# A change to a kernel

A Trainium2 kernel in raw Bass. Each change is traced through the code before it is run; then its result is given, and at the end why.

## The inputs

From the reference program:

~~~python
D_MODEL = 1024
BATCH = 1
SEQ = 512
DEPTH = 2
DEC_BATCH = 8
DEC_SEQ = 16
PAST_LEN = 512
CHUNK = 64
QBLOCK = 128
N_A = DEPTH // 2
N_B = DEPTH - N_A
H_A = 4
DK_A = D_MODEL // 2 // H_A
DV_A = D_MODEL // H_A
KD_A = H_A * DK_A
VD_A = H_A * DV_A
GATE_RANK = 16
GATE_TAU = 16.0
IN_A = 2 * KD_A + 2 * VD_A + GATE_RANK
H_B = 8
NOPE = 128
ROPE = 64
V_B = D_MODEL // H_B
VD_B = H_B * V_B
Q_LORA = 384
KV_LORA = 256
IN_B = Q_LORA + VD_B
ROPE_BASE = 10000.0
EPS = 1e-6
kernel_name = "yoco_gla_mla_streaming_step"
_drawn_inputs = setup_inputs
def setup_inputs(seed: int = 0) -> dict:
    key = jax.random.key(seed)
    ks = jax.random.split(key, 24)
    f32 = jnp.float32
    def w(k, shape, fan_in):
        return jax.random.normal(k, shape, f32) * (fan_in ** -0.5)
    def g(k, shape):
        return 1.0 + 0.05 * jax.random.normal(k, shape, f32)
    return {
        "x_prompt": jax.random.normal(ks[0], (BATCH, SEQ, D_MODEL), f32),
        "x_sample": jax.random.normal(ks[1], (DEC_BATCH, DEC_SEQ, D_MODEL), f32),
        "state_gla": jax.random.normal(ks[2], (N_A, DEC_BATCH, H_A, DK_A, DV_A), f32),
        "cache_ckv": jax.random.normal(ks[3], (DEC_BATCH, PAST_LEN, KV_LORA), f32),
        "cache_krope": jax.random.normal(ks[4], (DEC_BATCH, PAST_LEN, ROPE), f32),
        "a_norm_pre": g(ks[5], (N_A, D_MODEL)),
        "a_w_in": w(ks[6], (N_A, D_MODEL, IN_A), D_MODEL),
        "a_w_gate2": w(ks[7], (N_A, GATE_RANK, KD_A), GATE_RANK),
        "a_b_gate": 0.1 * jax.random.normal(ks[8], (N_A, KD_A), f32),
        "a_head_norm": g(ks[9], (N_A, VD_A)),
        "a_w_out": w(ks[10], (N_A, VD_A, D_MODEL), VD_A),
        "a_norm_post": g(ks[11], (N_A, D_MODEL)),
        "kv_norm": g(ks[12], (D_MODEL,)),
        "kv_w_down": w(ks[13], (D_MODEL, KV_LORA + ROPE), D_MODEL),
        "kv_latent_norm": g(ks[14], (KV_LORA,)),
        "kv_w_uk": w(ks[15], (KV_LORA, H_B * NOPE), KV_LORA),
        "kv_w_uv": w(ks[16], (KV_LORA, VD_B), KV_LORA),
        "b_norm_pre": g(ks[17], (N_B, D_MODEL)),
        "b_w_in": w(ks[18], (N_B, D_MODEL, IN_B), D_MODEL),
        "b_q_norm": g(ks[19], (N_B, Q_LORA)),
        "b_w_uq": w(ks[20], (N_B, Q_LORA, H_B * (NOPE + ROPE)), Q_LORA),
        "b_w_out": w(ks[21], (N_B, VD_B, D_MODEL), VD_B),
        "b_norm_post": g(ks[22], (N_B, D_MODEL)),
    }
def setup_inputs(seed=0):
    import zlib
    import numpy as np
    out = dict(_drawn_inputs(seed))
    spreads = {}
    factors = {}
    for name, (base, spread) in spreads.items():
        noise = np.random.default_rng([zlib.crc32(name.encode()), seed]).standard_normal(out[name].shape)
        drawn = base * np.exp(spread * noise) if base else spread * noise
        out[name] = __import__('jax').numpy.asarray(drawn.astype(out[name].dtype))
    for name, factor in factors.items():
        out[name] = (out[name] * factor).astype(out[name].dtype)
    return out
~~~

## The kernel

This version passes the check below. Parts that the changes do not touch are left out, as marked.

~~~python
import concourse.bass as bass
from concourse import mybir
from contextlib import ExitStack
P = 128
D = 1024
KD = D // P
SEQ = 512
SB, SL = 8, 16
PAST = 512
NP = SEQ // P
NT = NP + 1
TOK = NT * P
HALF = TOK // 2
HA, DK, DV = 4, 128, 256
RANK = 16
HB, NOPE, ROPE, VB = 8, 128, 64, 128
RH = ROPE // 2
QL, KL = 384, 256
KQ, KC = QL // P, KL // P
EPS = 1e-6
NEG = -float(2 ** 120)
# ... lines 22 to 27 stand in the diff
Z_ORDER = (0, HA, 2, 3, 1)
EARLY_GATE = 2
EARLY_TILES = 3
def columns(sizes):
    out, at = {}, 0
# ... lines 33 to 38 left out
def slabs():
# ... lines 40 to 56 left out
    gb = {("gb", s): halves("b_w_in", QL + s * 256, "b_norm_pre") for s in range(4)}
# ... lines 58 to 69 left out
SLABS = slabs()
# ... lines 71 to 74 left out
PITCH = {name: 2 * VG if name == "v0g" else PIECE for name in SLABS}
# ... lines 76 to 83 left out
def slabs_before():
    held, out = {}, {}
    for name in SLABS:
        out[name] = list(dict.fromkeys(held[at] for at in sorted(halves_of(name)) if at in held))
        held.update((at, name) for at in halves_of(name))
    return out
BEFORE = slabs_before()
def steps():
    out = []
    def load(name):
        out.extend(("piece", name, j) for j in range(len(SLABS[name])))
# ... lines 95 to 108 left out
    for h in range(HA):
        last = h + 1 == HA
        if h:
            out += [("e", h)] + [("qp", h)] * (h > 1) + [("q", h), ("k", h), ("qlo", h), ("klo", h)]
            load(("g", h))
            out += [("v", h), ("kT", h), ("vs", h)]
        out += [("sc", h)]
        if not h:
# ... lines 117 to 124 stand in the diff
            out += [("gl", t) for t in range(EARLY_GATE, NT - 1)] + [("oT", 0), ("gl", NT - 1)]
            out += [("oT", t) for t in range(1, NT)]
            load(("wo", "A", 1))
        else:
            load(("v", h + 1))
            out += [("o", h), ("lds", h + 1)]
    project_out(out, load, "A")
    latent_layer(out, load)
    project_out(out, load, "B")
    return out
def project_out(out, load, ph):
# ... lines 136 to 140 left out
    else:
        out += [("so",), ("soh",)]
        load(("wo", ph, 2))
        out += [("y", ph, 1), ("ys", ph, 0)]
        load(("wo", ph, 3))
        out += [("ys", ph, 1), ("y", ph, 2), ("ys", ph, 2), ("sum", ph)]
    if ph == "B":
        for t in range(NT):
            out += [("yt", ph, t), ("r", ph, t), ("oy", t)]
        return
# ... lines 151 to 160 stand in the diff
            out += [("lc", t - 4)]
def latent_layer(out, load):
    out += [("lcn",)]
    load("kq")
    out += [("qa",), ("qas",)]
    load(("gb", 3))
    out += [("kq",), ("kqs",), ("cn",), ("och",), ("qs",)]
    load(("gb", 2))
# ... lines 169 to 186 left out
def prompt_heads(out, load):
    for h in range(-1, HB):
        if h >= 0:
            out += [("T", h, 0), ("T", h, 1)]
        if h + 1 < HB:
            out += [("S", h + 1, 0), ("S", h + 1, 1), ("N", h + 1, 0), ("N", h + 1, 1)]
        else:
            out += [("ct", 2), ("cr", 2), ("cs", 0), ("ss", 1)]
# ... lines 195 to 214 stand in the diff
            out += [("cs", b + 1)]
        if b + 2 < SB:
            out += [("ss", b + 2)]
        if b > SB - 3:
            out += [("y0", b - SB + 2)]
# ... lines 220 to 231 stand in the diff
    "och": ("sp",), "y0": ("pe", "act", "dve"), "oy": ("sp",), "keep": ("sp",), "ldk": ("sp",), "yt": ("pe", "act", "dve"), "sum": ("pool",), "xk": ("act", "dve"), "xn": ("act",), "vx": ("pe",), "rq": ("pool",), "rr": ("pool",), "plo": ("dve",), "g0x": ("act", "dve"), "gw": ("act", "dve"),
    "gf": ("dve",), "gfh": ("act",), "vo": ("act",), "gfl": ("dve",), "vg": ("act", "dve"), "glT": ("pe", "act"), "g0": ("pe", "act", "dve"), "em": ("act",), "xT": ("pe", "act", "dve"),
    "z": ("pe", "dve", "act"), "ln": ("act",), "lg": ("dve",), "lgh": ("act", "dve"), "qp": ("pe",), "rs": ("act",), "c": ("pe", "act"), "e": ("act",),
# ... lines 235 to 245 stand in the diff
    "cr": ("sp", "act", "pool"), "ss": ("pe", "dve", "act"), "cs": ("sp", "act", "pool"),
# ... lines 247 to 252 stand in the diff
        return ("pe", "act")
    if step in APART:
        return ("sp", "act")
    if step[0] == "g0" and step[1] < EARLY_TILES:
        return ("pe",)
    if step[0] == "piece" and not any(w[5] for w in SLABS[step[1]][step[2]]):
        return ("sp", "act", "dve")
    return PARTS[step[0]]
# ... lines 261 to 284 stand in the diff
    at = {e: {} for e in ("pe", "act", "dve", "pool")}
    for s in STEPS:
        for e in at.keys() & set(parts(s)):
# ... lines 288 to 290 left out
def read_out(step):
    if step == ("qp", 1):
        return "act", *step
    if step[0] == "g0" and step[1] < EARLY_TILES:
        return "dve", "g0x", step[1]
    if step[0] in ("qp", "z"):
        return "dve", {"qp": "q", "z": "lg"}[step[0]], *step[1:]
    if step == ("c", 0):
        return "act", "e", 0
    return LAST_READER[step[0]], *step
# ... lines 301 to 308 stand in the diff
        one = s[0] in ONE_BANK
        if s in FIRST_BANKS:
            mine = list(FIRST_BANKS[s])
            numbers[s] = mine
            earlier[s] = list(dict.fromkeys(held[m] for m in mine if m in held))
            held.update((m, s) for m in mine)
            continue
        at += 0 if one else at % 2
        mine = [(at + i) % NBANK for i in range(1 if one else 2)]
        numbers[s], at = mine, at + len(mine)
        earlier[s] = list(dict.fromkeys(held[m] for m in mine if m in held))
        held.update((m, s) for m in mine)
# ... lines 321 to 343 left out
NSTAT = max(b for _, b in STAT.values())
# ... lines 345 to 347 left out
def program(nc, dram, outs):
    fp32, fp32r = mybir.dt.float32, mybir.dt.float32r
    ALU, ACT, AX = mybir.AluOpType, mybir.ActivationFunctionType, mybir.AxisListType
    MUL, ADD, SUB = ALU.mult, ALU.add, ALU.subtract
    (y_prompt, y_sample, st_prompt, st_sample, ckv_prompt, krope_prompt, ckv_sample, krope_sample) = outs
    kept = nc.dram_tensor("kept_rows", (P, NT, D), fp32, kind="Internal").ap()
    w_dram = {n: dram[n].rearrange("(k p) n -> p k n", p=P) for n in
              ("kv_w_down", "kv_w_uk", "kv_w_uv")}
    for n in ("a_w_in", "a_w_out", "b_w_in", "b_w_uq", "b_w_out"):
        w_dram[n] = dram[n][0].rearrange("(k p) n -> p k n", p=P)
    w_dram["w_ukT"] = dram["w_ukT"]
    w_dram["v0g"] = dram["v0g"]
    uq_rope = w_dram["b_w_uq"].rearrange("p k (h n) -> p k h n", n=NOPE + ROPE)
    ctx = ExitStack()
    with ctx:
        def sem(name):
            return ctx.enter_context(nc.semaphore(name))
        place = [-(-nc.sbuf_base // 64) * 64]
        def sb(name, shape, dt=fp32):
            size = 2 if dt == mybir.dt.bfloat16 else 4
            for n in shape[1:]:
                size *= n
            at = place[0]
            place[0] += -(-size // 32) * 32
            assert place[0] <= nc.sbuf_usable_end, (name, place[0], nc.sbuf_usable_end)
            return nc.alloc_sbuf_tensor_at(name, shape, dt, offset=at)
# ... lines 374 to 381 left out
        stage = [sb(f"stage{i}", [P, PIECE]) for i in range(NSTAGE)]
# ... lines 383 to 393 left out
        stat2 = sb("stat2", [P, NSTAT])
        junk = sb("junk", [P, D], mybir.dt.bfloat16)
        rows_at = place[0]
        rows = sb("rows", [P, NT, D])
        gate_at = place[0]
        gate3 = sb("gate3", [P, HA * DK], fp32r)
        place[0] = rows_at
        x_raw = sb("x_raw", [P, KD, TOK])
        place[0] = gate_at + 4 * HA * DK
# ... lines 403 to 408 left out
        Ep, Em = sb("Ep", [P, TOK]), sb("Em", [P, TOK])
# ... lines 410 to 412 left out
        qT, kT = pair("qT", [P, TOK]), pair("kT", [P, TOK])
# ... lines 414 to 416 left out
        scT_end, place[0] = place[0], kt_at
        kt = sb("kt", [P, TOK])
        place[0] = scT_end
        st_in = sb("st_in", [P, NP, DV])
        st = pair("st", [P, NP, DV])
        st_s = sb("st_s", [P, SB, DV])
# ... lines 423 to 428 left out
        place[0] = z_at
# ... lines 430 to 433 left out
        place[0] = z_at
        x_nat = sb("x_nat", [P, NT, D])
        assert place[0] <= lg_at
        place[0] = lg_at
# ... lines 438 to 440 left out
        place[0] = phase_at
        qS_at = place[0]
        x1 = sb("x1", [P, NT, D])
        qlT_at = place[0]
# ... lines 445 to 453 left out
        krn = sb("krn", [P, NT, ROPE])
        thb = sb("thb", [P, TOK])
        flat_rows = rows[:, :, :].rearrange("p t d -> p (t d)")
        qln = flat_rows[:, 0:NT * QL].rearrange("p (t n) -> p t n", n=QL)
        gateT = flat_rows.rearrange("p (h n) -> p h n", n=TOK)
        place[0] = rows_at
        oT_lo = sb("oT_lo", [P, HB, TOK], fp32r)
# ... lines 461 to 466 stand in the diff
        qS_s = sb("qS_s", [P, SB, HB, SL], fp32r)
        place[0] = qS_s_at
        oS_s = sb("oS_s", [P, HB, P], fp32r)
        place[0] = temp_at
        qrn, rtmp = [sb(f"qrn{i}", [P, HB * ROPE]) for i in range(2)], sb("rtmp", [P, HB * ROPE])
        place[0] = temp_at
# ... lines 473 to 475 left out
        place[0] = temp_at
        spT = pair("spT", [P, TOK])
        place[0] = prob_at
        sprob.append(sb("sprob1", [P, NT, P]))
        place[0] = gate_at
# ... lines 481 to 488 left out
        def put(at, name, shape, dt=fp32):
# ... lines 490 to 498 left out
        place[0] = lat_gain_at
        ctxn = sb("ctxn", [P, KL])
        place[0] = gate_at
        xB = sb("xB", [P, NT, D])
        assert place[0] <= block_at[3]
        place[0] = block_at[4]
# ... lines 505 to 528 left out
        def values_to(g, i, t):
            return vN[:, 4:HB, i, t, :] if g == 0 else vN[:, 0:4, i, t, :]
        def by_stream(x, h):
            return x.rearrange("p k b (h n) -> p k b h n", n=SL)[:, :, :, h, :]
        def S1(name, src=None, t=None):
            a, b = STAT[name]
            src = stat if src is None else src
            return src[:, a:b] if t is None else src[:, a + t:a + t + 1]
        done = {"pe": sem("tensor_done"), "act": sem("scalar_done"), "dve": sem("vector_done"), "pool": sem("gpsimd_done")}
# ... lines 538 to 544 stand in the diff
        def after(eng, who, *step):
            eng.wait_ge(done[who], AT[who][step])
# ... lines 547 to 550 left out
        def before_bank(eng, step):
            for old in BANK_BEFORE[step]:
                after(eng, *read_out(old))
            return banks(step)
        def weights(name):
            at = HALF_AT[name] * PIECE
            return [x[:, at:] for x in slab[SLAB_AT[name]]]
        def value(h):
            return vN[:, (h + 4) % HB, :, :, :]
        def spot(n, i):
            _kind, name, j = STAGED[n]
            _w, k0, k1, _c0, cols, _g = SLABS[name][j][i]
# ... lines 563 to 573 stand in the diff
        def used(name, j):
            return sum((w[2] - w[1]) * w[4] for w in SLABS[name][j])
        block = ctx.enter_context(nc.Block())
        @block.sync
# ... lines 578 to 585 stand in the diff
                    source = {"ct": "ckvT", "cr": "kropeT", "cs": "cache_ckv"}[step[0]]
# ... lines 587 to 596 stand in the diff
                    to = spot(n, i)
                    if w == "uq_rope":
# ... lines 599 to 607 stand in the diff
            sp.dma_start(gain["a_norm_pre"][:, :], dram["a_norm_pre"]).then_inc(first_gain_in, 16)
            load_stage(0)
# ... lines 610 to 613 left out
            for n in FIRST_WEIGHTS:
# ... lines 615 to 618 left out
            load_stage(NEXT_WEIGHTS)
# ... lines 620 to 624 left out
            for step in STEPS:
                if "sp" not in parts(step):
# ... lines 627 to 634 stand in the diff
                elif kind == "lds":
                    h = step[1]
                    if h == 0:
                        sp.dma_start(post[:, :], dram["a_norm_post"].to_broadcast([P, D])).then_inc(post_in, 16)
# ... lines 639 to 641 left out
                    else:
                        after(sp, "pe", "c", HA - 1)
# ... lines 644 to 657 stand in the diff
                elif kind == "keep":
                    t = step[1]
                    after(sp, "dve", "r", "A", t)
                    sp.dma_start(kept[:, t, :], x1[:, t, :]).then_inc(kept_out, 16)
                elif kind == "ldk":
                    after(sp, "pe", "sv", SB - 1)
                    sp.wait_ge(kept_out, 16 * NT)
                    sp.dma_start(xB[:, :, :], kept).then_inc(rest_in, 16)
                elif kind == "och":
# ... lines 667 to 669 left out
                    sp.dma_start(post[:, :], dram["b_norm_post"].to_broadcast([P, D])).then_inc(post_in, 16)
# ... lines 671 to 684 left out
        def _(pool):
            own = [0]
            def link(ins):
                own[0] += 1
                ins.then_inc(pool_own, 1)
                pool.wait_ge(pool_own, own[0])
# ... lines 691 to 698 left out
            link(pool.memset(minus_half[:, :], -0.5))
            link(pool.memset(raw(gl3[:, :, :]), 0.0))
            for c in (RANK, 32 + RANK):
                pool.memset(raw(gl3[:, :, c:c + 1]), 1.0).then_inc(ones_set, 1)
            for step in STEPS:
                if "pool" not in parts(step):
                    continue
                kind = step[0]
# ... lines 707 to 713 stand in the diff
                            last = pool.tensor_tensor(spot(n, i), spot(n, i), over(gain[g][:, k0:k1], cols), MUL)
                elif kind == "rq":
                    pool.wait_ge(done["act"], AT["act"][("xn", NT - 1)])
                    r = S1(("r",), stat2)
                    link(pool.tensor_scalar(r, S1(("x",)), 1.0 / D, EPS, MUL, ADD))
                    last = pool.tensor_tensor(r, r, minus_half[:, 0:NT], ALU.pow)
                elif kind == "rr":
                    r, rr = S1(("r",), stat2), S1(("rr",), stat2)
# ... lines 722 to 738 left out
                elif kind == "r":
                    _, ph, t = step
# ... lines 741 to 777 left out
        def _(act):
            def copy(out, in_):
                return act.activation(out, in_, ACT.Copy)
# ... lines 781 to 783 left out
            for step in STEPS:
                if "act" not in parts(step):
                    continue
                kind = step[0]
                who = parts(step)[parts(step).index("act") - 1] if parts(step)[0] != "act" else None
                if who and who != "sp":
                    after(act, who, *step)
                bank, row = banks(step) if step in BANK_NO else (None, None)
                if kind == "piece":
# ... lines 793 to 805 stand in the diff
                    last = act.activation(hat[0][:, k, :], x_raw[:, k, :], ACT.Copy, scale=gain["a_norm_pre"][:, k:k + 1])
# ... lines 807 to 810 left out
                elif kind == "gw":
                    act.wait_ge(gate_in, 16)
                    last = copy(gate3[:, :], gate_raw[:, :])
# ... lines 814 to 838 left out
                elif kind == "c":
                    h = step[1]
                    for a, (t, m) in enumerate(C_TILES):
                        v = bank[:, a, 0:m * (P + 2)].rearrange("p (t n) -> p t n", n=P + 2)
                        copy(cumT[:, h, t * P:(t + m) * P].rearrange("p (t n) -> p t n", n=P), v[:, :, 0:P])
                        last = act.activation(decay[:, h, t:t + m].unsqueeze(2), v[:, :, P:P + 1], ACT.Exp)
                elif kind == "e":
# ... lines 846 to 852 stand in the diff
                        for a, (t, m) in enumerate(C_TILES):
                            v = first_cum(a, m)
                            act.activation(Ep[:, t * P:(t + m) * P].rearrange("p (t n) -> p t n", n=P), v[:, :, 0:P], ACT.Exp)
# ... lines 856 to 896 left out
                elif kind == "gts":
                    after(act, "dve", "k", step[1])
                    last = act.activation(Em[:, 0:DV], bank[:, 0, 0:DV], ACT.Tanh, scale=S1(("rh",), stat2, NP))
                elif kind == "U":
                    last = copy(st[0][:, 1:, :], st_in[:, 1:, :])
                elif kind == "o":
                    for t in range(NP):
# ... lines 904 to 909 stand in the diff
                        last = act.activation(junk[:, i * 256:(i + 1) * 256], row[:, i * 256:(i + 1) * 256], ACT.Square, accum_out=S1(("y", ph, t), t=s))
                elif kind == "y0":
                    last = act.activation(junk[:, 0:256], bank[:, 0, 0:256], ACT.Square, accum_out=S1(("y", "B", step[1]), t=0))
                elif kind == "yt":
                    _, ph, t = step
                    last = act.activation(junk[:, 0:256], bank[:, 0, 0:256], ACT.Square, scale=D ** -0.5, accum_out=S1(("y", ph, t), t=3))
                elif kind == "rs":
# ... lines 917 to 942 left out
                elif kind == "gb":
                    _, s, j = step
# ... lines 945 to 955 left out
                elif kind == "vh":
                    _, g, t = step
                    last = act.activation(values_to(g, 0, t), bank[:, 0, :].rearrange("p (h n) -> p h n", n=VB), ACT.Copy, scale=0.5)
                elif kind == "qabs":
                    last = copy(by_stream(qab[0][:, :, :, :], step[1]), bank[:, 0, 0:KL].rearrange("p (k b n) -> p k b n", k=KC, n=SL))
                elif kind == "S":
                    _, h, u = step
                    for j, (i, c0) in enumerate(zip(UNITS[u], (0, UNITS[u][0] + 1))):
                        last = act.activation(prob[u][:, c0:c0 + i + 1, :], bank[:, j, 0:(i + 1) * P].rearrange("p (s n) -> p s n", n=P),
                                              ACT.Exp, bias=S1(("S", h, u), stat2, j), accum_out=S1(("S", h, u), t=j))
                elif kind == "T":
# ... lines 967 to 973 stand in the diff
                        after(act, "pe", "O", (1, 4)[b])
# ... lines 975 to 981 stand in the diff
                        after(act, "pe", "O", (2, 5)[b])
# ... lines 983 to 989 stand in the diff
                        after(act, "pe", "O", HB - 2 + b)
                        after(act, "pe", "S", HB - 1, 1)
                        after(act, "pe", "qabs", HB - 1)
                    last = copy(cn_hi[b % 2][:, :, :], staged_as(kind, step))
                elif kind == "ss":
# ... lines 995 to 1010 left out
        def _(dve):
            own = [0]
            def link(ins):
                own[0] += 1
                ins.then_inc(dve_own, 1)
                dve.wait_ge(dve_own, own[0])
            def tt(out, a, b, op):
                return dve.tensor_tensor(out, a, b, op)
            def low(lo, full, hi):
                return dve.tensor_tensor(lo, full, raw(hi), SUB)
# ... lines 1021 to 1036 left out
            for step in STEPS:
# ... lines 1038 to 1040 left out
                if parts(step)[0] != "dve":
                    after(dve, parts(step)[parts(step).index("dve") - 1], *step)
                bank, row = banks(step) if step in BANK_NO else (None, None)
                if kind in ("piece", "plo"):
                    _, name, j = step
                    after(dve, "act", "piece", name, j)
# ... lines 1047 to 1053 stand in the diff
                elif kind == "gw":
                    last = low(gate3[32:64, :], gate_raw[32:64, :], gate3[32:64, :])
# ... lines 1056 to 1069 left out
                    last = dve.scalar_tensor_tensor(rows[:, t, 0:DV], first_gate(t), 1.0, banks(("g0", t))[0][:, 0, 0:DV], ADD, MUL)
# ... lines 1071 to 1083 left out
                elif kind == "q":
# ... lines 1085 to 1097 left out
                    mine = q_own[:, :, :].rearrange("p (g e) n -> p g e n", e=2)
# ... lines 1099 to 1143 left out
                elif kind == "U":
                    if step[1]:
                        dve.wait_ge(final_out, 16 * step[1])
                    for t in range(NP):
# ... lines 1148 to 1153 left out
                        if t < NP - 1:
                            link(dve.tensor_scalar(st_in[:, nxt, :], u, e_end, decay[:, step[1], t + 1:t + 2], MUL, MUL))
                        else:
                            last = dve.tensor_scalar(st_in[:, 0, :], u, e_end, None, MUL)
                elif kind == "Slo":
                    after(dve, "act", "U", step[1])
                    last = low(st[1][:, 1:, :], st_in[:, 1:, :], st[0][:, 1:, :])
                elif kind == "Us":
# ... lines 1162 to 1171 stand in the diff
                        v = rows[:, t, h * DV:(h + 1) * DV]
                        o = row[:, i * DV:(i + 1) * DV]
                        last = (dve.scalar_tensor_tensor(v, o, S1(("o", h), stat2, t), v, MUL, MUL) if h + 1 < HA or t < EARLY_GATE
                                else dve.tensor_scalar(v, o, S1(("o", h), stat2, t), None, MUL))
# ... lines 1176 to 1181 stand in the diff
                    t = slice(0, NP) if kind == "y" else slice(NP, NT)
                    m = NP if kind == "y" else 1
                    y = rows if ph == "A" else y_rows
                    dve.wait_ge(post_in, 32 if ph == "A" else 48)
                    last = tt(y[:, t, s * 256:(s + 1) * 256], row[:, 0:m * 256].rearrange("p (t n) -> p t n", n=256),
                              times(post[:, s * 256:(s + 1) * 256], m), MUL)
                elif kind == "yt":
                    _, ph, t = step
# ... lines 1190 to 1192 left out
                elif kind == "r":
                    _, ph, t = step
# ... lines 1195 to 1200 left out
                    last = dve.tensor_scalar(rows[:, t, :], x1[:, t, :], S1(("x1", t), stat2), None, MUL)
# ... lines 1202 to 1217 left out
                elif kind in ("qa", "qas", "kq", "kqs"):
# ... lines 1219 to 1221 left out
                    if kind[0] == "q":
                        last = dve.tensor_copy(qln[:, t, 0:256], v)
                    else:
# ... lines 1225 to 1233 stand in the diff
                    last = low(qlT[1][:, :, c], bank[:, 0, 0:QL].rearrange("p (k n) -> p k n", n=P), qlT[0][:, :, c])
                elif kind == "gb":
                    _, s, j = step
                    last = dve.scalar_tensor_tensor(gateT[:, 2 * s + j, :].rearrange("p (a n) -> p a n", a=2),
                                                    thb[:, :].rearrange("p (a n) -> p a n", a=2),
                                                    1.0, bank[:, :, 0:HALF], ADD, MUL)
# ... lines 1240 to 1252 left out
                elif kind == "qn":
                    hi, lo = (x[:, :].rearrange("p (a n) -> p a n", a=2) for x in qN)
# ... lines 1255 to 1257 left out
                elif kind == "vh":
                    _, g, t = step
                    last = dve.scalar_tensor_tensor(values_to(g, 1, t), bank[:, 0, :].rearrange("p (h n) -> p h n", n=VB), 0.5, raw(values_to(g, 0, t)), MUL, SUB)
                elif kind == "qabs":
                    hi, lo = (by_stream(x[:, :, :, :], step[1]) for x in qab)
# ... lines 1263 to 1266 left out
                elif kind == "S":
                    _, h, u = step
# ... lines 1269 to 1272 left out
                elif kind == "N":
                    _, h, u = step
# ... lines 1275 to 1307 left out
        def _(pe):
# ... lines 1309 to 1335 left out
            for step in STEPS:
                if "pe" not in parts(step):
                    continue
                kind = step[0]
                bank, row = before_bank(pe, step) if step in BANK_NO else (None, None)
                if kind in ("xT", "oT"):
                    t = step[-1]
# ... lines 1343 to 1349 stand in the diff
                    k = step[1]
                    after(pe, "dve", "xk", k)
                    after(pe, "dve", "piece", "v0g", k // 2)
                    w = [x[:, k * VG:(k + 1) * VG] for x in weights("v0g")]
                    for t in range(NT):
                        last = mm3(banks(("vg", t // 2))[0][:, t % 2, 0:VG], cut(hat, A_, k, slice(t * P, (t + 1) * P)), w, k == 0, k == KD - 1)
# ... lines 1356 to 1414 left out
                elif kind == "Us":
                    _, h, j = step
# ... lines 1417 to 1444 left out
                elif kind in ("y", "ys"):
                    _, ph, s = step
# ... lines 1447 to 1451 left out
                elif kind == "yt":
                    _, ph, t = step
# ... lines 1454 to 1457 left out
                elif kind == "cT":
                    t = step[1]
                    after(pe, "dve", "kqs")
                    for c in range(KC):
                        pe.transpose(bank[:, 0, c * P:(c + 1) * P], ckvn[:, t, c * P:(c + 1) * P], ident)
                    last = pe.transpose(bank[0:ROPE, 1, 0:P], krn[:, t, :], ident)
                elif kind in ("qa", "qas"):
                    last = natural(row, "ql0", range(NP) if kind == "qa" else [NP], 256, KD, hat)
                elif kind in ("kq", "kqs"):
# ... lines 1467 to 1473 stand in the diff
                    _, s, j = step
                    ready(("gb", s))
                    w = [x[:, :].rearrange("p (k n) -> p k n", n=256) for x in weights(("gb", s))]
# ... lines 1477 to 1504 left out
                elif kind == "vh":
                    _, g, t = step
# ... lines 1507 to 1517 left out
                elif kind == "S":
                    _, h, u = step
# ... lines 1520 to 1529 left out
                elif kind == "T":
                    _, h, u = step
# ... lines 1532 to 1592 left out
    before = (i[:, None] <= i[None, :]).astype(np.float32)
# ... lines 1594 to 1604 left out
    row = (i == 0).astype(np.float32)[:, None]
# ... lines 1606 to 1610 left out
def kernel(**inputs):
# ... lines 1612 to 1624 left out
    at = 2 * HA * DK
# ... lines 1626 to 1629 left out
    for at in (0, 32):
# ... lines 1631 to 1635 left out
    for name, a in data.items():
        arrays[f"in_{name}_dram"] = a
        dram[name] = nc.dram_tensor(f"in_{name}_dram", a.shape, _mybir.dt.from_np(a.dtype), kind="ExternalInput").ap()
# ... lines 1639 to 1642 left out
~~~

## The check

Each version is built for the chip and then run in the instruction-level simulator with its race detector on. The run must end, and the outputs must be finite and agree with the reference within bounds. A version can fail by a data race, a semaphore race, a deadlock, NaN or inf, wrong values, a read of memory that it has not written, or a refusal by the build. The simulator fills memory that was never written with NaN and refuses most reads of bytes that still belong to an earlier tile.

## Change 1, to the kernel above

~~~diff
--- before.py
+++ after.py
@@ -22,6 +22,7 @@
 SCALE = (NOPE + ROPE) ** -0.5
 PIECE = 1024
 NSTAGE = 4
+NWIDE = 6
 NBANK = 8
 VG = DV + RANK
 WARM = 6
@@ -117,8 +118,9 @@
             out += [("vo",), ("U", h), ("sclo", h), ("Slo", h), ("stp", h), ("piece", ("qk", 1), 1), ("qp", 1)]
         else:
             out += [("sclo", h), ("U", h), ("Slo", h), ("stp", h)]
+            out += [("gl", t) for t in range(EARLY_GATE)] if last else []
             load(("wo", "A", 0) if last else ("qk", h + 1))
-            out += [("gl", t) for t in range(EARLY_GATE)] if last else [("gt", h), ("gts", h)]
+            out += [] if last else [("gt", h), ("gts", h)]
         out += [("os", h), ("Us", h, 0), ("Us", h, 1), ("sts", h)]
         if last:
             out += [("o", h), ("ldr",)]
@@ -151,10 +153,14 @@
     for t in range(NT + 4):
         if t < NT:
             out += [("yt", ph, t), ("r", ph, t), ("keep", t)]
-        if 0 <= t - 1 < NT:
-            out += [("rs", t - 1), ("rx", t - 1)]
+        if t == NT:
+            out += [("rs", NT - 1)]
         if 0 <= t - 3 < NT:
             out += [("xT", "B", t - 3)]
+        if 0 <= t - 1 < NT - 1:
+            out += [("rs", t - 1)]
+        if 0 <= t - 1 < NT:
+            out += [("rx", t - 1)]
         if t == NT + 1:
             load("ql0")
         if 0 <= t - 4 < NT:
@@ -195,20 +201,28 @@
         if h + 2 < HB:
             out += [("qn", h + 2), ("kh", h + 2)]
         if h == 6:
-            out += [("ss", 0), ("cr", 1)]
+            out += [("ss", 0)]
         if h >= 0:
             out += [("O", h), ("Oh", h)]
         if h + 2 < HB:
-            out += [("qabs", h + 2)]
+            out += [("qabs", h + 2)] if h != -1 else []
+        if h == 0:
+            out[out.index(("T", 0, 1)) + 1:out.index(("T", 0, 1)) + 1] = [("qabs", 1)]
         if 0 <= h < 4:
             load(("hd", h + 4))
         elif h == 4:
             out += [("ct", 0), ("cr", 0)]
         elif h == 5:
-            out += [("ct", 1)]
+            out += [("ct", 1), ("cr", 1)]
 def samples(out, load):
     for b in range(SB):
         out += [("st", b)]
+        if b in (2, 4):
+            out += [("piece", ("wo", "B", 0), b // 2 - 1)]
+        elif b in (5, 6):
+            out += [("piece", "uv", b - 5)]
+        elif b == 7:
+            load(("wo", "B", 1))
         if b + 3 < SB:
             out += [("ct", b + 3), ("cr", b + 3)]
         if b + 1 < SB:
@@ -220,12 +234,6 @@
         if b:
             out += [("cx", b - 1)]
         out += [("sv", b)]
-        if b in (2, 4):
-            out += [("piece", ("wo", "B", 0), b // 2 - 1)]
-        elif b in (5, 6):
-            out += [("piece", "uv", b - 5)]
-        elif b == 7:
-            load(("wo", "B", 1))
     out += [("ldk",), ("y0", 2), ("cx", SB - 1), ("y0", 3)]
 PARTS = {
     "const": ("sp", "pool"), "piece": ("sp", "pool", "act", "dve"), "lds": ("sp",), "sts": ("sp",), "stp": ("sp",), "ldr": ("sp",),
@@ -235,11 +243,11 @@
     "q": ("dve", "act"), "k": ("pe", "dve", "act"), "qlo": ("dve",), "klo": ("dve",),
     "v": ("pe", "act", "dve"), "vs": ("pe", "act", "dve"), "kT": ("pe", "act", "dve"), "sc": ("pe", "dve", "act"),
     "sclo": ("dve",), "gt": ("pe", "act", "dve"), "gts": ("pe", "act", "dve"), "U": ("pe", "dve", "act"),
-    "Slo": ("dve",), "os": ("pe", "act", "pool", "dve"), "o": ("pe", "act", "pool", "dve"), "Us": ("pe", "dve"),
+    "Slo": ("dve",), "os": ("pe", "act", "pool", "dve"), "o": ("pe", "act", "pool", "dve"), "Us": ("pe", "dve", "act"),
     "oT": ("pe", "act", "dve"), "y": ("pe", "act", "dve"), "ys": ("pe", "act", "dve"), "r": ("pool", "dve"),
     "rx": ("pool", "dve"), "lc": ("pe", "act", "dve"), "lcn": ("pool", "dve"), "gl": ("pe", "act", "dve"),
     "cn": ("act", "dve"), "cT": ("pe", "act", "dve"), "qa": ("pe", "act", "dve"), "qas": ("pe", "act", "dve"),
-    "kq": ("pe", "act", "dve"), "kqs": ("pe", "act", "dve"), "qs": ("pool", "dve"), "gb": ("pe", "act", "dve"),
+    "kq": ("pe", "act", "dve"), "kqs": ("pe", "act", "dve"), "qs": ("pool", "act"), "gb": ("pe", "act", "dve"),
     "qT": ("pe", "act", "dve"), "qr": ("pe", "dve"), "qrT": ("pe", "act", "dve"), "qn": ("pe", "act", "dve"),
     "N": ("dve",), "Oh": ("act", "dve"), "cx": ("pe", "act", "dve"), "soh": ("act", "dve"), "kh": ("pe", "act", "dve"), "vh": ("pe", "act", "dve"), "qabs": ("pe", "act", "dve"),
     "S": ("pe", "dve", "act"), "T": ("pe", "act", "dve"), "O": ("pe", "dve"), "ct": ("sp", "act", "dve"),
@@ -247,6 +255,8 @@
     "st": ("pe", "act", "dve"), "sv": ("pe", "dve"), "so": ("pe", "dve"),
 }
 def parts(step):
+    if step == ("rx", NT - 1):
+        return ("pool", "act")
     if step == ("c", 0):
         return ("pe",)
     if step == ("qp", 1):
@@ -261,24 +271,46 @@
 LAST_READER = {k: [e for e in p if e in ("act", "dve")][-1] for k, p in PARTS.items() if "pe" in p and len(p) > 1}
 LAST_READER.update({k: "dve" for k in ("k", "sc", "U")})
 LAST_READER["S"] = LAST_READER["ss"] = "act"
-LAST_READER["vg"] = "dve"
+LAST_READER["vg"] = LAST_READER["Us"] = "dve"
 STEPS = steps()
 assert len(set(STEPS)) == len(STEPS)
 STAGED = [s for s in STEPS if s[0] in ("piece", "ct", "cr", "cs")]
 STAGED_NO = {s: n for n, s in enumerate(STAGED)}
+FIRST_WIDE, LAST_WIDE = STAGED_NO["ct", 2], STAGED_NO["cs", SB - 1]
+def share_stages():
+    at, held, mine, old = 0, {}, [], []
+    for n in range(len(STAGED)):
+        ring = NWIDE if FIRST_WIDE <= n <= LAST_WIDE else NSTAGE
+        at = min(range(ring), key=lambda i: held.get(i, -1))
+        mine.append(at)
+        old.append(held.get(at))
+        held[at] = n
+    return mine, old
+STAGE_OF, STAGE_OLD = share_stages()
+def next_loads():
+    out, at = {}, -1
+    for n in range(len(STAGED)):
+        if n < NSTAGE or n in FIRST_WEIGHTS or n == NEXT_WEIGHTS:
+            continue
+        old = STAGE_OLD[n] if STAGE_OLD[n] is not None else FIRST_WIDE - 2
+        at = max(at, old)
+        out.setdefault(at, []).append(n)
+    return {n: out.get(n, []) for n in range(len(STAGED))}
+STAGE_NEXT = {}
 APART = [("piece", ("qk", 0), j) for j in range(2)]
 def low_step(step):
     return ("plo", *step[1:]) if step in APART else step
 FIRST_WEIGHTS = [STAGED_NO["piece", ("g", 0), j] for j in range(2)]
 NEXT_WEIGHTS = STAGED_NO["piece", ("qk", 0), 0]
+STAGE_NEXT.update(next_loads())
 assert [s[1:] for s in STAGED if s[0] == "piece"] == [(name, j) for name, pieces in SLABS.items() for j in range(len(pieces))]
 def stage_counts():
-    count, out = [0] * NSTAGE, []
+    count, out = [0] * NWIDE, []
     for n, step in enumerate(STAGED):
         windows = SLABS[step[1]][step[2]] if step[0] == "piece" else [("cache", 0, 1)]
         for w, k0, k1, *_ in windows:
-            count[n % NSTAGE] += 16 * (k1 - k0 if w == "uq_rope" else 1)
-        out.append(count[n % NSTAGE])
+            count[STAGE_OF[n]] += 16 * (k1 - k0 if w == "uq_rope" else 1)
+        out.append(count[STAGE_OF[n]])
     return out
 STAGE_COUNT = stage_counts()
 def count_parts():
@@ -301,8 +333,8 @@
 BANKED = [("vg", i) for i in range(3)] + [s for s in STEPS if "pe" in PARTS[s[0]] and s[0] != "vx"]
 ONE_BANK = ("z", "g0", "gl", "vs", "gts", "lc", "qT", "kh", "vh", "qabs", "O", "sv", "cx", "y0", "ys", "yt", "qas", "kqs", "os", "qr")
 FIRST_BANKS = {("vg", 0): (0, 1), ("vg", 1): (2, 3), ("vg", 2): (4,), ("g0", 0): (5,), ("g0", 1): (6,), ("g0", 2): (7,), ("glT",): (0, 1),
-               ("z", 0): (0,), ("z", HA): (1,), ("z", 2): (2,), ("z", 3): (3,), ("z", 1): (6,), ("qp", 0): (4, 5), ("g0", 3): (7,), ("g0", 4): (6,),
-               ("c", 0): (0, 1), ("k", 0): (2, 3), ("c", 1): (6, 7), ("c", 2): (0, 1), ("kT", 0): (4, 5), ("c", 3): (2, 3)}
+               ("z", 0): (0,), ("z", HA): (1,), ("z", 2): (2,), ("z", 3): (3,), ("z", 1): (6,), ("qp", 0): (4, 5), ("g0", 3): (7,), ("g0", 4): (0,),
+               ("c", 0): (2, 3), ("k", 0): (6, 7), ("c", 1): (0, 1), ("c", 2): (2, 3), ("kT", 0): (4, 5), ("c", 3): (6, 7)}
 def bank_numbers():
     at, held, numbers, earlier = FIRST_BANKS["c", 3][-1] + 1, {}, {}, {}
     for s in BANKED:
@@ -461,6 +493,9 @@
         place[0] = qlT_at
         y_rows = sb("y_rows", [P, NT, D])
         sprob = [sb("sprob0", [P, NT, P])]
+        for i in range(NSTAGE, NWIDE):
+            place[0] = qlT_at + 4 * D * (i - NSTAGE + 2)
+            stage.append(sb(f"stage{i}", [P, PIECE]))
         place[0] = qS_at
         qS = sb("qS", [P, HB, SEQ], fp32r)
         qS_s_at = place[0]
@@ -538,7 +573,7 @@
         act_own, dve_own, pool_own = sem("scalar_own"), sem("vector_own"), sem("gpsimd_own")
         consts_in, const_r_in, x_in, gains_in = sem("consts_in"), sem("const_r_in"), [sem(f"x{k}_in") for k in range(KD)], sem("gains_in")
         first_gain_in, x_nat_in = sem("first_gain_in"), [sem(f"x_nat{t}_in") for t in range(NT)]
-        stage_in = [sem(f"stage{i}_in") for i in range(NSTAGE)]
+        stage_in = [sem(f"stage{i}_in") for i in range(NWIDE)]
         state_in, state_out, final_out, rest_in, post_in = sem("state_in"), sem("state_out"), sem("final_out"), sem("rest_in"), sem("post_in")
         latent_out, y_out, kept_out = sem("latent_out"), sem("y_out"), sem("kept_out")
         ones_set, own_set, gate_in = sem("ones_set"), sem("own_set"), sem("gate_in")
@@ -563,11 +598,11 @@
             if name == "kq":
                 wide = sum(w[4] for w in SLABS[name][j])
                 at = sum(w[4] for w in SLABS[name][j][:i])
-                return stage[n % NSTAGE][:, 0:(k1 - k0) * wide].rearrange("p (k n) -> p k n", n=wide)[:, :, at:at + cols]
+                return stage[STAGE_OF[n]][:, 0:(k1 - k0) * wide].rearrange("p (k n) -> p k n", n=wide)[:, :, at:at + cols]
             at = sum((w[2] - w[1]) * w[4] for w in SLABS[name][j][:i])
-            return stage[n % NSTAGE][:, at:at + (k1 - k0) * cols].rearrange("p (k n) -> p k n", n=cols)
+            return stage[STAGE_OF[n]][:, at:at + (k1 - k0) * cols].rearrange("p (k n) -> p k n", n=cols)
         def staged_as(kind, step):
-            x = stage[STAGED_NO[step] % NSTAGE]
+            x = stage[STAGE_OF[STAGED_NO[step]]]
             if kind == "cr":
                 return x[:, 0:PAST]
             return x[:, :].rearrange("p (k n) -> p k n", n=PAST if kind == "ct" else KL)
@@ -578,8 +613,11 @@
         def _(sp):
             def load_stage(n):
                 step = STAGED[n]
-                if n >= NSTAGE:
-                    old = STAGED[n - NSTAGE]
+                if STAGE_OLD[n] is None and n >= NSTAGE:
+                    after(sp, "pe", "kh", HB - 1)
+                    after(sp, "pe", "vh", 1, NP - 1)
+                elif STAGE_OLD[n] is not None:
+                    old = STAGED[STAGE_OLD[n]]
                     after(sp, parts(old)[-1] if old not in APART else "dve", *low_step(old))
                 if step[0] != "piece":
                     b, m = step[1], PAST if step[0] == "cr" else KC * PAST
@@ -587,10 +625,10 @@
                     from_ = dram[source][b]
                     if step[0] == "ct":
                         from_ = from_.rearrange("p k n -> p (k n)")
-                    to = stage[n % NSTAGE][:, 0:m]
+                    to = stage[STAGE_OF[n]][:, 0:m]
                     if step[0] == "cs":
                         from_, to = from_.rearrange("(s p) n -> p s n", p=P), to.rearrange("p (s n) -> p s n", n=KL)
-                    sp.dma_start(to, from_).then_inc(stage_in[n % NSTAGE], 16)
+                    sp.dma_start(to, from_).then_inc(stage_in[STAGE_OF[n]], 16)
                     return
                 _kind, name, j = step
                 for i, (w, k0, k1, c0, cols, _g) in enumerate(SLABS[name][j]):
@@ -599,9 +637,9 @@
                         h0 = c0 // ROPE
                         for k in range(k0, k1):
                             sp.dma_start(to[:, k, :].rearrange("p (h n) -> p h n", n=ROPE),
-                                         uq_rope[:, k, h0:h0 + 4, NOPE:NOPE + ROPE]).then_inc(stage_in[n % NSTAGE], 16)
+                                         uq_rope[:, k, h0:h0 + 4, NOPE:NOPE + ROPE]).then_inc(stage_in[STAGE_OF[n]], 16)
                     else:
-                        sp.dma_start(to, w_dram[w][:, k0:k1, c0:c0 + cols]).then_inc(stage_in[n % NSTAGE], 16)
+                        sp.dma_start(to, w_dram[w][:, k0:k1, c0:c0 + cols]).then_inc(stage_in[STAGE_OF[n]], 16)
             def load_x(k):
                 sp.dma_start(x_raw[:, k, :], dram["xT"][:, k, :]).then_inc(x_in[k], 16)
             load_x(0)
@@ -627,8 +665,7 @@
                     continue
                 kind = step[0]
                 if step in STAGED_NO:
-                    n = STAGED_NO[step] + NSTAGE
-                    if n < len(STAGED) and n not in FIRST_WEIGHTS and n != NEXT_WEIGHTS:
+                    for n in STAGE_NEXT[STAGED_NO[step]]:
                         load_stage(n)
                 elif kind == "const":
                     sp.dma_start(const_raw[:, :], dram["const_r"]).then_inc(const_r_in, 16)
@@ -644,14 +681,14 @@
                     sp.dma_start(st_s[:, :, :], dram["state_gla"][0, :, h].rearrange("b k v -> k b v")).then_inc(state_in, 16)
                 elif kind == "sts":
                     h = step[1]
-                    after(sp, "dve", "Us", h, 1)
+                    after(sp, "act", "Us", h, 1)
                     sp.dma_start(st_sample[0, :, h].rearrange("b k v -> k b v"), st_s[:, :, :]).then_inc(state_out, 16)
                 elif kind == "stp":
                     h = step[1]
                     after(sp, "dve", "U", h)
                     sp.dma_start(st_prompt[0, 0, h], st_in[:, 0, :]).then_inc(final_out, 16)
                 elif kind == "ldr":
-                    for who, s in (("dve", ("Us", HA - 1, 1)), ("act", ("o", HA - 1)), ("pe", ("Us", HA - 1, 1))):
+                    for who, s in (("act", ("Us", HA - 1, 1)), ("act", ("o", HA - 1)), ("pe", ("Us", HA - 1, 1))):
                         after(sp, who, *s)
                     sp.dma_start(x1[:, 0:NP, :], dram["x_prompt"][0].rearrange("(t p) d -> p t d", p=P)).then_inc(rest_in, 16)
                     sp.dma_start(x1[:, NP, :], dram["x_sample"].rearrange("b l d -> (b l) d")).then_inc(rest_in, 16)
@@ -707,7 +744,7 @@
                 if kind == "piece":
                     _, name, j = step
                     n = STAGED_NO[step]
-                    pool.wait_ge(stage_in[n % NSTAGE], STAGE_COUNT[n])
+                    pool.wait_ge(stage_in[STAGE_OF[n]], STAGE_COUNT[n])
                     pool.wait_ge(gains_in, 16 * (len(gain) - 1))
                     for i, (w, k0, k1, c0, cols, g) in enumerate(SLABS[name][j]):
                         if g:
@@ -793,13 +830,13 @@
                     _, name, j = step
                     n = STAGED_NO[step]
                     if who == "sp":
-                        act.wait_ge(stage_in[n % NSTAGE], STAGE_COUNT[n])
+                        act.wait_ge(stage_in[STAGE_OF[n]], STAGE_COUNT[n])
                     if name == ("wo", "B", 1):
                         after(act, "pe", "ss", SB - 1)
                     for b in BEFORE[name]:
                         after(act, "pe", *USERS[b])
                     m = used(name, j)
-                    last = copy(weights(name)[0][:, j * PITCH[name]:j * PITCH[name] + m], stage[n % NSTAGE][:, 0:m])
+                    last = copy(weights(name)[0][:, j * PITCH[name]:j * PITCH[name] + m], stage[STAGE_OF[n]][:, 0:m])
                 elif kind == "xk":
                     k = step[1]
                     act.wait_ge(x_in[k], 16)
@@ -846,7 +883,6 @@
                     h = step[1]
                     if h:
                         after(act, "dve", "k", h - 1)
-                        after(act, "dve", "Us", h - 1, 1)
                         act.activation(Ep[:, :], cumT[:, h, :], ACT.Exp)
                         last = act.activation(Em[:, :], cumT[:, h, :], ACT.Exp, scale=-1.0)
                     else:
@@ -904,6 +940,17 @@
                         last = act.activation(junk[:, t * DV:(t + 1) * DV], row[:, t * DV:(t + 1) * DV], ACT.Square, accum_out=S1(("o", step[1]), t=t))
                 elif kind == "os":
                     last = act.activation(junk[:, 0:DV], row[:, 0:DV], ACT.Square, accum_out=S1(("o", step[1]), t=NP))
+                elif kind == "Us":
+                    _, h, j = step
+                    for b in range(4 * j, 4 * j + 4):
+                        last = act.activation(st_s[:, b, :], st_s[:, b, :], ACT.Copy, scale=Ep[:, SEQ + b * SL + SL - 1:SEQ + (b + 1) * SL])
+                elif kind == "qs":
+                    after(act, "dve", "kqs")
+                    for t in range(NT):
+                        last = act.activation(qln[:, t, :], qln[:, t, :], ACT.Copy, scale=S1(("qa",), stat2, t))
+                elif kind == "rx":
+                    t = step[1]
+                    last = act.activation(rows[:, t, :], x1[:, t, :], ACT.Copy, scale=S1(("x1", t), stat2))
                 elif kind in ("y", "ys"):
                     _, ph, s = step
                     for i, t in enumerate(range(NP) if kind == "y" else [NP]):
@@ -967,7 +1014,7 @@
                     last = copy(pT[step[2]][0][:, :], row[:, 0:TOK])
                 elif kind == "ct":
                     b, n = step[1], STAGED_NO[step]
-                    act.wait_ge(stage_in[n % NSTAGE], STAGE_COUNT[n])
+                    act.wait_ge(stage_in[STAGE_OF[n]], STAGE_COUNT[n])
                     if b > 1:
                         after(act, "pe", "ss", b - 2)
                     else:
@@ -975,7 +1022,7 @@
                     last = copy(sT_hi[b % 2][:, :, :], staged_as(kind, step))
                 elif kind == "cr":
                     b, n = step[1], STAGED_NO[step]
-                    act.wait_ge(stage_in[n % NSTAGE], STAGE_COUNT[n])
+                    act.wait_ge(stage_in[STAGE_OF[n]], STAGE_COUNT[n])
                     if b > 1:
                         after(act, "pe", "ss", b - 2)
                     else:
@@ -983,7 +1030,7 @@
                     last = copy(skS[b % 2][:, :], staged_as(kind, step))
                 elif kind == "cs":
                     b, n = step[1], STAGED_NO[step]
-                    act.wait_ge(stage_in[n % NSTAGE], STAGE_COUNT[n])
+                    act.wait_ge(stage_in[STAGE_OF[n]], STAGE_COUNT[n])
                     if b > 1:
                         after(act, "pe", "sv", b - 2)
                     else:
@@ -1047,7 +1094,7 @@
                     m = used(name, j)
                     hi, lo = weights(name)
                     c = slice(j * PITCH[name], j * PITCH[name] + m)
-                    last = low(lo[:, c], stage[STAGED_NO["piece", name, j] % NSTAGE][:, 0:m], hi[:, c])
+                    last = low(lo[:, c], stage[STAGE_OF[STAGED_NO["piece", name, j]]][:, 0:m], hi[:, c])
                 elif kind == "xk":
                     k = step[1]
                     last = dve.scalar_tensor_tensor(hat[1][:, k, :], x_raw[:, k, :], gain["a_norm_pre"][:, k:k + 1], raw(hat[0][:, k, :]), MUL, SUB)
@@ -1162,10 +1209,7 @@
                     _, h, j = step
                     dve.wait_ge(state_in, 16 * (h + 1))
                     v = st_s[:, 4 * j:4 * j + 4, :]
-                    link(tt(v, row.rearrange("p (b n) -> p b n", n=DV), v, ADD))
-                    for b in range(4 * j, 4 * j + 4):
-                        e = Ep[:, SEQ + b * SL + SL - 1:SEQ + (b + 1) * SL]
-                        last = dve.tensor_scalar(st_s[:, b, :], st_s[:, b, :], e, None, MUL)
+                    last = tt(v, row.rearrange("p (b n) -> p b n", n=DV), v, ADD)
                 elif kind in ("o", "os"):
                     h = step[1]
                     for i, t in enumerate(range(NP) if kind == "o" else [NP]):
@@ -1176,6 +1220,8 @@
                 elif kind == "y0":
                     t = step[1]
                     dve.wait_ge(post_in, 48)
+                    if t > 1:
+                        after(dve, "pool", "cs", SB - 1)
                     last = tt(y_rows[:, t, 0:256], bank[:, 0, 0:256], post[:, 0:256], MUL)
                 elif kind in ("y", "ys"):
                     _, ph, s = step
@@ -1225,9 +1271,6 @@
                         link(rotate(krn[:, t, :], v[:, :, 0:ROPE],
                                     [cst(c).rearrange("p (t n) -> p t n", n=RH)[:, t, :] for c in ("cos", "sin")], thb))
                         last = dve.tensor_copy(qln[:, t, 256:QL], v[:, :, ROPE:ROPE + QL - 256])
-                elif kind == "qs":
-                    for t in range(NT):
-                        last = dve.tensor_scalar(qln[:, t, :], qln[:, t, :], S1(("qa",), stat2, t), None, MUL)
                 elif kind == "qT":
                     t = step[1]
                     c = slice(t * P, (t + 1) * P)
@@ -1343,7 +1386,7 @@
                     if kind == "oT":
                         after(pe, "dve", *(("gl", t) if t >= EARLY_GATE else ("o", HA - 1)))
                     else:
-                        after(pe, "dve", "rx", t)
+                        after(pe, parts(("rx", t))[-1], "rx", t)
                     for k in range(KD):
                         last = pe.transpose(row[:, k * P:(k + 1) * P], rows[:, t, k * P:(k + 1) * P], ident)
                 elif kind == "vx":
@@ -1467,7 +1510,7 @@
                     last = natural(row, "kq", [NP] if kind == "kqs" else range(NP), ROPE + QL - 256, KD, hat)
                 elif kind == "qT":
                     t = step[1]
-                    after(pe, "dve", "qs")
+                    after(pe, "act", "qs")
                     for k in range(KQ):
                         last = pe.transpose(bank[:, 0, k * P:(k + 1) * P], qln[:, t, k * P:(k + 1) * P], ident)
                 elif kind == "gb":
~~~

### Trace

1. The hunks in order.
 - `NWIDE = 6`.
 - Last head: both early `gl` steps move ahead of `load(("wo","A",0))`.
 - Phase A `project_out`: `rs`, `xT` and `rx` are re-ordered.
 - `prompt_heads`: `cr 1` moves from h=6 to h=5, and `qabs 1` moves to just after `("T",0,1)`.
 - `samples`: pieces come before `ct b+3`.
 - `PARTS`: `Us` gains act, `qs` becomes pool+act, and `("rx",4)` becomes pool+act.
 - `LAST_READER["Us"]` is dve.
 - Stage tables: `share_stages`, `next_loads`, and `stage_counts` per slot.
 - `FIRST_BANKS`: g0 4, c 0, k 0, c 1, c 2 and c 3 change banks.
 - Two stages are laid over `y_rows`; `stage_in` has 6 semaphores.
 - `load_stage` gets new waits; `sts` and `ldr` wait on act.
 - The wait on `Us` leaves `e`; act gains bodies for `Us`, `qs` and `rx`.
 - `y0` waits for pool `cs 7`; `xT` and `qT` wait on new engines.

2. `Us` on act. Does the multiply see the finished sum? `parts` is ("pe","dve","act"), so the generic `after(act, who, *step)` waits for dve `Us h j`. That dve step is now one `tt`, whose completion is `last`. The `link` went together with its dependent multiply, and `own` is counted at build time. Act then scales `st_s[:, b, :]` in place by the `[P,1]` slice `Ep[:, 512+16b+15]`. That is legal: an ACTIVATE takes a per-partition pointer scale. For h=0, j=0 this covers b=0..3; for j=1 it covers b=4..7. The Ep writer is `e h`, many act instructions earlier, with a wait on dve results between. The bank of `Us` is read only by dve, and the override to dve says so.

3. `e h` lost `after(act,"dve","Us",h-1,1)`. Which dve reads did it cover? It covered Ep in the old `Us`, and also Em, which `gts` fills with tanh and dve may read. In `steps`, `gts h` precedes `Us h 1`, and act runs `Us h 1` before `e h+1`, having waited there for dve `Us h 1`. So both covers survive. `sts` and `ldr` wait on act `Us`, which implies the dve sum. That closes.

4. Early `gl`. `load` takes no bank, so the bank order is unchanged. Later `gl` steps still use the same weights after the `wo A 0` load, so that load cannot be waiting for `gl` to free them.

5. Phase A loop, t=0..8. At t=1: rs 0, rx 0. At t=3: xT 0, rs 2, rx 2. At t=5: rs 4, xT 2, rx 4. At t=7: xT 4. Every `xT t` follows `rx t` by two trips. `rx 4` on act waits for pool `rx 4`, and pool depends on `rs 4`, which precedes it on act. `xT B 4` waits on `parts(("rx",4))[-1]`, which is act. No cycle. dve no longer writes `rows[:,4,:]` there; later writers such as `gb` into `gateT` come after the PE's transposes.

6. `qs` on act. qln is written by dve in qa, qas, kq and kqs; act waits for pool `qs` and for dve `kqs`, the last of them. `qT` waits for act `qs`. `gb 3` is issued between qa and kq: does it touch qln? qln is flat 0..1920; gateT rows 6 and 7 start at 3840. Disjoint.

7. `qabs 1`. At h=0 the list is T 0 0, T 0 1, qabs 1, S 1, ..., qn 2. The single `qN` pair, holding head 1 from h=-1, is overwritten only by qn 2, after qabs 1 on PE. `hd 5` is loaded at h=1, after it. Banks follow the new order through `bank_numbers`.

8. `cr 1` sits at the end of h=5; its act branch waits for PE `O (2,5)[1]` = O 5, already in that trip. Whether skS[1] needs more than O 5 is in left-out layout lines.

9. Stage ring. Below FIRST_WIDE, `min(held)` gives n mod 4, as before. Let F be ct 2: ct0=F-4, cr0=F-3, ct1=F-2, cr1=F-1. n=F takes slot 4, old None; n=F+1 takes slot 5, old None. F+2 replaces F-4, F+3 replaces F-3, F+4 replaces F-2, F+5 replaces F-1. `next_loads` puts F..F+4 at the trip of F-2 and F+5 at F-1. Each of these waits is for an item no later than the current step, so sp cannot block its own supplier here. Skipped FIRST_WEIGHTS and NEXT_WEIGHTS keep the old schedule. After cs 7 the ring returns to slots 0..3, with olds already past.

10. Counts. `STAGE_COUNT` accumulates per slot in n order. A slot is reloaded only after `parts(old)[-1]`, whose chain waited for the old count. So one load is in flight per slot, which the Trainium skill asks for when DMAs share a semaphore. Slots 4 and 5 start at zero.

11. Memory of slots 4 and 5: qlT_at + 8192 and + 12288, 4096 bytes each, exactly y_rows tiles 2 and 3. Earlier contents: qlT is read by PE for head queries. The first loads wait for PE `kh 7`, after qn 7, and for `vh 1 3`; matmuls finish in order, as the Trainium skill states on TensorE. Exactly what lies from about 15360 up, and whether an `och` DMA still reads it, is left out. The first load into slot 5 is `cr`, 512 floats, ending at 14336.

12. Tile reuse. y0 0 and y0 1 write tiles 0 and 1. y0 2 and y0 3 wait for pool `cs 7`. That follows act `cs 7`, hence all act stage reads in the wide range; dve's own reads are in earlier steps, and dve waits for its own `vector_done` count after each step. Pool `cs 7` needs act and PE sv 5, all earlier, so no cycle. sprob0 keeps its place after y_rows, because the new placement is followed by `place[0] = qS_at`.

13. Pieces in samples. `wo B 1` waits for ss 7, which is issued at b=5; its new place at b=7, after st 7, is later. Piece order still matches SLABS: wo B 0, uv, wo B 1. Act at b=7 waits for PE work already issued before it.

14. Banks. The pairs rotate: c 0 and c 2 on (2,3), k 0 and c 3 on (6,7), c 1 on (0,1). Only the first holders change. c 0 now waits for `lg 2` and `lg 3`; g0 4 for the reader of bank 0's holder, `lg 0` if z 0 has run. Could those come after c 0 or g0 4 in STEPS and lock? k 0 already waited for lg 2 and lg 3. The order of c 0 against them is in left-out lines, so it stays open. The next free bank starts at 8, taken mod 8.

15. Weighing. No printed line yields a fault. The remaining exposures are the first-head bank order (a deadlock) and older contents under slots 4 and 5 (a race). The riskiest new access is the DMA into y_rows tiles 2 and 3. It is closed at the start by `after(sp,"pe","kh",HB-1)` with the `vh` wait, and at the end by `after(dve,"pool","cs",SB-1)`. The forecast is a pass.

Verdict before the run: it passes the check (chance of passing: 77 in 100).

### Result

The version passed the check. It also gave the right result on a Trainium2 chip.

## Why change 1 passed

A near version failed with a data race:

~~~text
RaceCondition: Single-core race (core 0)
READ(rows_70) without proper synchronization with prior op WRITE(rows_70) which is DVE instruction #252, but this READ is only synchronized with DVE instructions through #251.
Prior Instruction I-2907 : DVE TensorCopy wait:S[scalar_done]>=173 out=[dt.float32@rows_70_set:[[5120, 128], [384, 4], [1, 256]]] in=[dt.float32@bank3_set:[[1024, 128], [1, 1024]]]  update:S[vector_done]++1
Current Instruction I-1524 : ACT Activation wait:S[gpsimd_done]>=40 out=[dt.float32@rows_70_set:[[5120, 128], [1, 384]]] in=[dt.float32@rows_70_set:[[5120, 128], [1, 384]], 0, dt.float32@stat2_68_set+110:[[160, 128], [1, 1]], 0] func=ActivationFunctionType.Copy 
~~~

From that version to this one:

~~~diff
--- before.py
+++ after.py
@@ -946,4 +946,5 @@
                         last = act.activation(st_s[:, b, :], st_s[:, b, :], ACT.Copy, scale=Ep[:, SEQ + b * SL + SL - 1:SEQ + (b + 1) * SL])
                 elif kind == "qs":
+                    after(act, "dve", "kqs")
                     for t in range(NT):
                         last = act.activation(qln[:, t, :], qln[:, t, :], ACT.Copy, scale=S1(("qa",), stat2, t))
~~~

The `qs` scaling of `qln` moved from the Vector engine to act, while `qa`, `qas`, `kq` and `kqs` still write `qln` on dve. On dve, the old `qs` came after those writers, and dve waits for its own `vector_done` count after each step, so it knew their writes complete. On act nothing of that remains. `qs` has parts ("pool","act"), so its generic wait covers only pool, which computes the row factors. `after(act, "dve", "kqs")` restores the order: `kqs` is the last dve step that writes `qln`, and its count in `vector_done` covers the earlier ones.

The near version lacks exactly that line. Its ACT Activation waits only for `gpsimd_done` >= 40 and reads 384 columns of `rows_70`. The unordered DVE TensorCopy #252 writes 4 tiles of 256 columns at pitch 384, which is the shape of `qln[:, t, 0:256]` in `qa`. Act was ordered only through #251. The rule comes from the message: a read on one engine needs a synchronised chain to the other engine's write. The Trainium skill agrees that engines synchronise only through semaphores.

The new stages over `y_rows` tiles 2 and 3 are held by the waits on `kh`, `vh` and, for `y0`, pool `cs 7`. The full version passed in simulation and on the chip; the near version has no chip run.

The trace in hindsight. The forecast was right. Step 6 decided it by naming act's wait for dve `kqs`.
- Step 6, "`gb 3` is issued between qa and kq": false. The code there has `load(("gb", 3))`, a weight load; no `gateT` write is printed there.
- Step 14, "Only the first holders change": false. `FIRST_BANKS["c", 3][-1] + 1` went from 4 to 8, bank 0 modulo 8, so later automatic banks move too.
- Step 12, "`sprob0` keeps its place after y_rows, because the new placement is followed by `place[0] = qS_at`": the reason is false. `sprob0` is allocated before the loop that places the two stages; the later `place[0] = qS_at` only fixes where `qS` goes.

Step 4's freedom from waiting was inferred. Steps 5 (pool's wait on `rs 4`), 8, 11, 13 and 14 rested partly on left-out lines. The pass settles their open doubts for this schedule: no deadlock from the first-head banks, and no race reported under slots 4 and 5 or `skS`.

To carry over. When an in-place step moves to another engine, list the writers of its buffer that stayed behind and find a wait on the last of them; a wait on the helper that supplies the scale need not cover them.
